# A change to a kernel

A Trainium2 kernel in raw Bass. Each change is traced through the code before it is run; then its result is given, and at the end why.

## The inputs

From the reference program:

~~~python
D_MODEL = 2048
BATCH = 1
SEQ = 256
DEPTH = 2
DEC_BATCH = 8
DEC_SEQ = 1
PAST_LEN = 2048
PAGE_SIZE = 128
N_A_LAYERS = DEPTH // 2
N_B_LAYERS = DEPTH - N_A_LAYERS
DN_HEAD_DIM = 128
DN_QK_HEADS = D_MODEL // 128
DN_V_HEADS = 2 * DN_QK_HEADS
DN_KEY_DIM = DN_QK_HEADS * DN_HEAD_DIM
DN_VAL_DIM = DN_V_HEADS * DN_HEAD_DIM
DN_CONV_DIM = 2 * DN_KEY_DIM + DN_VAL_DIM
DN_CONV_W = 4
DN_CHUNK = 64
DN_IN_DIM = DN_CONV_DIM + DN_VAL_DIM + 2 * DN_V_HEADS
SWA_HEAD_DIM = 64
SWA_HEADS = D_MODEL // SWA_HEAD_DIM
SWA_KV_HEADS = SWA_HEADS // 8
SWA_GROUP = SWA_HEADS // SWA_KV_HEADS
SWA_Q_DIM = SWA_HEADS * SWA_HEAD_DIM
SWA_KV_DIM = SWA_KV_HEADS * SWA_HEAD_DIM
WINDOW = 128
ATTN_SCALE = SWA_HEAD_DIM ** -0.5
REL_BUCKETS = 32
REL_MAX_DIST = 128
D_FF = -(-8 * D_MODEL // (3 * 256)) * 256
EPS = 1e-6
kernel_name = 'yoco_gated_deltanet_swa_sink_step'
_drawn_inputs = setup_inputs
def setup_inputs(seed: int = 0) -> dict:
    key = jax.random.key(seed)
    ks = jax.random.split(key, 24)
    def nrm(k, shape, scale):
        return jax.random.normal(k, shape, jnp.float32) * scale
    D = D_MODEL
    dt = jnp.exp(jax.random.uniform(ks[11], (N_A_LAYERS, DN_V_HEADS), jnp.float32,
                                    minval=math.log(1e-3), maxval=math.log(1e-1)))
    return {
        'x_prompt': nrm(ks[0], (BATCH, SEQ, D), 1.0),
        'x_sample': nrm(ks[1], (DEC_BATCH, DEC_SEQ, D), 1.0),
        'state_delta': nrm(ks[2], (N_A_LAYERS, DEC_BATCH, DN_V_HEADS, DN_HEAD_DIM, DN_HEAD_DIM), 0.05),
        'state_conv': nrm(ks[3], (N_A_LAYERS, DEC_BATCH, DN_CONV_W - 1, DN_CONV_DIM), 1.0),
        'cache_k_win': nrm(ks[4], (DEC_BATCH, WINDOW, SWA_KV_HEADS, SWA_HEAD_DIM), 1.0),
        'cache_v_win': nrm(ks[5], (DEC_BATCH, WINDOW, SWA_KV_HEADS, SWA_HEAD_DIM), 1.0),
        'norm_mix': 1.0 + nrm(ks[6], (DEPTH, D), 0.05),
        'norm_ffn': 1.0 + nrm(ks[7], (DEPTH, D), 0.05),
        'w_in_a': nrm(ks[8], (N_A_LAYERS, D, DN_IN_DIM), D ** -0.5),
        'conv_w_a': nrm(ks[9], (N_A_LAYERS, DN_CONV_W, DN_CONV_DIM), DN_CONV_W ** -0.5),
        'a_log': jnp.log(jax.random.uniform(ks[10], (N_A_LAYERS, DN_V_HEADS), jnp.float32, minval=1.0, maxval=16.0)),
        'dt_bias': dt + jnp.log(-jnp.expm1(-dt)),
        'gnorm_a': 1.0 + nrm(ks[12], (N_A_LAYERS, DN_HEAD_DIM), 0.05),
        'w_out_a': nrm(ks[13], (N_A_LAYERS, DN_VAL_DIM, D), DN_VAL_DIM ** -0.5),
        'norm_kv': 1.0 + nrm(ks[14], (D,), 0.05),
        'w_kv': nrm(ks[15], (D, 2 * SWA_KV_DIM), D ** -0.5),
        'w_q_b': nrm(ks[16], (N_B_LAYERS, D, SWA_Q_DIM), D ** -0.5),
        'w_o_b': nrm(ks[17], (N_B_LAYERS, SWA_Q_DIM, D), SWA_Q_DIM ** -0.5),
        'sinks': nrm(ks[18], (N_B_LAYERS, SWA_HEADS), 0.5),
        'rel_bias': nrm(ks[19], (REL_BUCKETS, SWA_HEADS), 0.5),
        'w_gate_up': nrm(ks[20], (DEPTH, D, 2 * D_FF), D ** -0.5),
        'w_down': nrm(ks[21], (DEPTH, D_FF, D), D_FF ** -0.5),
        'norm_final': 1.0 + nrm(ks[22], (D,), 0.05),
    }
def setup_inputs(seed=0):
    import zlib
    import numpy as np
    out = dict(_drawn_inputs(seed))
    spreads = {}
    factors = {'sinks': 6.522}
    for name, (base, spread) in spreads.items():
        noise = np.random.default_rng([zlib.crc32(name.encode()), seed]).standard_normal(out[name].shape)
        drawn = base * np.exp(spread * noise) if base else spread * noise
        out[name] = __import__('jax').numpy.asarray(drawn.astype(out[name].dtype))
    for name, factor in factors.items():
        out[name] = (out[name] * factor).astype(out[name].dtype)
    return out
~~~

## The kernel

This version passes the check below. Parts that the changes do not touch are left out, as marked.

~~~python
from contextlib import ExitStack
import concourse.bass as bass
import numpy as np
from concourse import mybir
ALU = mybir.AluOpType
ACT = mybir.ActivationFunctionType
AX = mybir.AxisListType
F32 = mybir.dt.float32
F32R = mybir.dt.float32r
ds = bass.ds
P = 128
HP = P // 2
# ... lines 13 to 47 left out
def yoco_step(nc, x_prompt, x_sample, state_delta, state_conv, cache_k, cache_v, norm_mix, norm_ffn,
# ... lines 49 to 71 left out
    UNIT = {"out": 2 * KT // 2, "q": 4, "o": KT // 2, "gu": KT // 2, "down": FT // 2, "kv": KT // 2}
# ... lines 73 to 88 left out
    def chunk(base, per, g, j):
        a, s = divmod(base + j, RAW)
        return (per // RAW) * g + a, s
# ... lines 92 to 96 left out
    with ctx:
# ... lines 98 to 103 left out
        bank = lower + [upper[:, i, :] for i in range(4)]
# ... lines 105 to 209 left out
        with low:
# ... lines 211 to 216 left out
            part = sb("part", [P, 4, T], F32, low)
# ... lines 218 to 259 left out
        w_used = sem("w_used")
# ... lines 261 to 364 left out
        at_brow = sem("at_brow")
        at_bst = sem("at_bst")
        sinks_in = sem("sinks_in")
        at_pe = sem("at_pe")
        k_out = sem("k_out")
        bias_in = sem("bias_in")
        dec_bias_in = sem("dec_bias_in")
        kwin_in = sem("kwin_in")
        vwin_in = sem("vwin_in")
        vrow_in = sem("vrow_in")
        key_last = sem("key_last")
        t_turned = sem("t_turned")
        t_copied = sem("t_copied")
        p_s = sem("p_s")
        p_add = sem("p_add")
        p_max = sem("p_max")
        p_exp = sem("p_exp")
        p_den = sem("p_den")
        p_norm = sem("p_norm")
        p_turn = sem("p_turn")
        p_copy = sem("p_copy")
        p_o = sem("p_o")
        p_hi = sem("p_hi")
        p_lo = sem("p_lo")
        d_q = sem("d_q")
        d_s = sem("d_s")
        d_soft = sem("d_soft")
        d_exp = sem("d_exp")
        d_norm = sem("d_norm")
        d_back = sem("d_back")
        d_pT = sem("d_pT")
        d_o = sem("d_o")
        d_hi = sem("d_hi")
        d_lo = sem("d_lo")
        y_stored = sem("y_stored")
        y_turned = sem("y_turned")
        y_part = sem("y_part")
        y_even = sem("y_even")
        y_odd = sem("y_odd")
        stored = sem("stored")
        def after(eng, s, value):
            if not isinstance(value, int) or value > 0:
                eng.wait_ge(s, value)
        def score(n):
            if n % 3 < 2:
                return scores_sb[:, n % 3, :, :]
            return f_pair[:, :, :].rearrange("p a n -> p (a n)")[:, 0:6 * WINDOW].rearrange("p (h k) -> p h k", h=2)
        def bc(ap, dim, n):
            shape = list(ap.shape)
            return ap.unsqueeze(dim).broadcast_to(shape[:dim] + [n] + shape[dim:])
        def split_hi(act, c):
            q, s = c
            act.wait_ge(w_landed[s], 32 * q + 32)
            after(act, w_used, 4 * q + (s - SPL + 1))
            nc.scalar.activation(w_hi[:, s % SPL, :], w_raw[:, s, :], ACT.Copy).then_inc(hi_ready, 1)
        def split_lo(eng, c):
            q, s = c
            ops = nc.gpsimd if eng is nc.gpsimd else nc.vector
            eng.wait_ge(hi_ready, 4 * q + (s + 1))
# ... lines 424 to 430 stand in the diff
            if ends is not None:
                pe.wait_ge(lo_ready, 4 * q + (s + 1))
                for n, (t, bk, xh, xl, first, last) in enumerate(tl):
                    nc.tensor.matmul(bank[bk][:, 0:T], high(t), xh, start=first, stop=False)
                    nc.tensor.matmul(bank[bk][:, 0:T], high(t), xl, start=False, stop=False)
                    m = nc.tensor.matmul(bank[bk][:, 0:T], low(t), xh, start=False, stop=last)
                    if last and n < len(tl) - 1:
                        m.then_inc(ends, 1)
                m.then_inc(w_used, 1)
# ... lines 440 to 446 stand in the diff
                pe.wait_ge(lo_ready, 4 * q + (s + 1))
                for t, bk, xh, xl, first, last in tl:
                    m = nc.tensor.matmul(bank[bk][:, 0:T], low(t), xh, start=False, stop=last)
                m.then_inc(w_used, 1)
        def load(sp, c, *halves):
            q, s = c
            if not (isinstance(q, int) and q == 0):
                after(sp, lo_ready, 4 * q + (s - RAW + 1))
                sp.wait_ge(masks_in_s, 16)
            for i, src in enumerate(halves):
                dst = w_raw[:, s, i * ELEMS // 2:(i + 1) * ELEMS // 2]
                sp.dma_start(dst.rearrange("p (k n) -> p k n", k=src.shape[1]), src).then_inc(w_landed[s], 16)
        def rows2(view, k, n, cols):
            return view[:, k:k + n // 2, cols], view[:, k + n // 2:k + n, cols]
        w_in_v = w_in[0].rearrange("(k p) n -> p k n", p=P)
        w_out_v = w_out[0].rearrange("(k p) n -> p k n", p=P)
        w_gu_v = [w_gate_up[l].rearrange("(k p) n -> p k n", p=P) for l in range(2)]
        w_down_v = [w_down[l].rearrange("(k p) n -> p k n", p=P) for l in range(2)]
        w_kv_v = w_kv.rearrange("(k p) n -> p k n", p=P)
        w_q_v = w_q[0].rearrange("(k p) n -> p k n", p=P)
        w_o_v = w_o[0].rearrange("(k p) n -> p k n", p=P)
        U_OUT = 2
        U_GU = [U_OUT + 4, 0]
        U_DOWN = [U_GU[0] + FT // 2, 0]
        U_KV = U_DOWN[0] + 4
        U_Q = U_KV + 1
        U_O = U_Q + 8
        U_GU[1] = U_O + 4
        U_DOWN[1] = U_GU[1] + FT // 2
        U_END = U_DOWN[1] + 4
        STAGE = {"ffn0": 0, "kv": 1, "mix1": 1, "ffn1": 2, "final": 3}
        GAIN = {"ffn0": 2, "kv": 4, "mix1": 1, "ffn1": 3}
        def split_count(which, n):
            return 1 + {"ffn0": n, "mix1": 4 + n if n < 3 else 11, "kv": 7 + n, "ffn1": 12 + n}[which]
        UNITS_SQUARED = [U_OUT, U_DOWN[0], U_O, U_DOWN[1]]
        UNITS_SPLIT = split_count("ffn1", 3)
        YPARTS = 4
        def y_bank(i):
            return bank[(3, 4, 5, 6, 7, 3, 4, 5)[i]]
        COPIES = 16 * 2 * NB
        assert HEADS == 2 * GROUPS and NB + 2 < GROUPS
        def root_act(act, k, bk=0):
            if k:
                nc.scalar.preload_act_table_set("natural_log_exp_and_others")
            nc.scalar.activation(rstd[:, :], bank[bk][:, 0:T], ACT.Ln, bias=bias_c[:, 0:1],
                                 scale=1.0 / D).then_inc(norm_ln, 1)
            act.wait_ge(norm_ln, k + 1)
            nc.scalar.activation(rstd[:, :], rstd[:, :], ACT.Exp, scale=-0.5).then_inc(norm_rstd, 1)
        def first_scale(dve, j):
            after(dve, norm_lo, j - 1)
            for t in (2 * j, 2 * j + 1):
                m = nc.vector.scalar_tensor_tensor((norm_h, norm_sq)[j % 2][:, t % 2, :], x_first[:, t, :],
                                                   gains[:, t:t + 1], rstd[:, :], ALU.mult, ALU.mult)
            m.then_inc(norm_scaled, 1)
        def first_hi(act, j):
            act.wait_ge(norm_scaled, j + 1)
            nc.scalar.activation(h_hi[:, 2 * j:2 * j + 2, :], (norm_h, norm_sq)[j % 2][:, :, :], ACT.Copy
                                 ).then_inc(norm_hi, 1)
        def first_lo(dve, j):
            dve.wait_ge(norm_hi, j + 1)
            nc.vector.tensor_tensor(h_lo[:, 2 * j:2 * j + 2, :], (norm_h, norm_sq)[j % 2][:, :, :],
                                    h_hi[:, 2 * j:2 * j + 2, :].bitcast(F32), ALU.subtract).then_inc(norm_lo, 1)
        def square_unit(act, k, n):
            act.wait_ge(u_read, n + (UNITS_SQUARED[k] + 1))
            after(act, part_ready, n + 4 * k)
            nc.scalar.activation(f_sq[:, :, :], x_res[:, 4 * n:4 * n + 4, :], ACT.Square).then_inc(unit_squared, 1)
        def part_unit(dve, k, n):
            dve.wait_ge(unit_squared, n + (4 * k + 1))
            nc.vector.tensor_tensor(f_sq[:, 0:2, :], f_sq[:, 0:2, :], f_sq[:, 2:4, :], ALU.add).then_inc(part_half, 1)
            if n == 0 or k == 3:
                dve.wait_ge(part_half, 7 * k + n + 1)
                nc.vector.tensor_tensor(part[:, n:n + 1, :], f_sq[:, 0:1, :], f_sq[:, 1:2, :], ALU.add
                                        ).then_inc(part_ready, 1)
            else:
# ... lines 521 to 523 left out
                nc.vector.tensor_tensor(part[:, 0:1, :], part[:, 0:1, :], f_sq[:, 0:1, :], ALU.add).then_inc(part_ready, 1)
        def norm_pe(pe, which, bk):
# ... lines 526 to 528 left out
            nc.tensor.matmul(bank[bk][:, 0:T], ones, part[:, 0, :], start=True, stop=True).then_inc(norm_added, 1)
        def norm_act(act, which, bk):
            k = STAGE[which]
            act.wait_ge(norm_added, k + 2)
            root_act(act, k + 1, bk)
# ... lines 534 to 552 left out
        def unit_act(act, k, n, slot):
            last = k == 1 and n == 3
            if slot == 0 and k < 3:
                hi_unit(act, "kv" if last else BEFORE[k], n)
# ... lines 557 to 563 left out
            elif slot == 2 and last:
                hi_unit(act, "mix1", 3)
        def unit_dve(dve, k, n, slot):
            last = k == 1 and n == 3
            if slot == 1 and k < 3:
                lo_unit(dve, "kv" if last else BEFORE[k], n)
            elif slot == 2:
                part_unit(dve, k, n)
            elif slot == 3 and last:
# ... lines 573 to 598 left out
        def act_after_delta(act):
            def columns(base, per, k, last=False, done=0):
                for j in range(done, 4 * per):
                    u, slot = divmod(j, per)
                    if not (last and j == 4 * per - 1):
# ... lines 604 to 620 left out
            def ffn(l):
                per = UNIT["gu"]
                def once(i, first=False):
                    for j in range(2 * per):
                        split_hi(act, chunk(C_GU[l], 2 * per, i, j + 1))
                        if first and j < 3:
                            unit_act(act, 2 * l, 3, j)
                        elif first and j == 5:
# ... lines 629 to 633 left out
                        elif j == per:
                            silu(l, 2 * i)
                        elif j == per + 2:
# ... lines 637 to 640 left out
                columns(C_DOWN[l], UNIT["down"], 2 * l + 1, last=l == 1)
# ... lines 642 to 746 left out
                            decode_hi(kv)
                            turned_out(2 * (i - 2) + 1)
                        elif i >= 2:
                            heads_hi(2 * (i - 2))
                    elif j == 2:
                        if i == 9:
                            heads_hi(2 * (i - 2) + 1)
                            continue
                        if i >= 2:
                            turned_out(2 * (i - 2) + 1)
                        exponentials(i - 1, 0)
                        if i >= 3 and odd:
                            decode_probs_out(kv)
                    elif i < 9:
                        if odd and i >= 3:
                            decode_hi(kv)
                        if i >= 2:
                            heads_hi(2 * (i - 2) + 1)
                        exponentials(i - 1, 1)
            columns(C_O, UNIT["o"], 2, done=8)
            act.wait_ge(stored, 16 * 5)
            ffn(1)
            act.wait_ge(part_ready, 15)
            for n in range(4):
                act.wait_ge(u_read, U_DOWN[1] + 4 + n)
                nc.scalar.activation(f_sq[:, n, :], x_res[:, KT - 4 + n, :], ACT.Square).then_inc(unit_squared, 1)
            for c in range(3):
                act.wait_ge(norm_added, 5 + c)
                n = 1 if c < 2 else NB
                nc.scalar.activation(y_root[:, c:c + n], bank[c][:, 0:n], ACT.Ln, bias=bias_c[:, 0:1], scale=1.0 / D
                                     ).then_inc(norm_ln, 1)
            act.wait_ge(norm_ln, 4 + 3)
            nc.scalar.activation(y_root[:, :], y_root[:, :], ACT.Exp, scale=-0.5).then_inc(norm_rstd, 1)
            act.wait_ge(norm_rstd, 5)
            for i in range(0, KT // 2, 2):
                act.wait_ge(y_turned, i + 1 + (i > 5))
                for b in range(NBLK):
                    m = nc.scalar.activation(y_tok[:, b, 2 * P * i:2 * P * (i + 1)], y_bank(i)[:, 2 * P * b:2 * P * (b + 1)],
                                             ACT.Copy, scale=y_root[:, b:b + 1])
                m.then_inc(y_even, 1)
                if i == 4:
                    act.wait_ge(y_turned, 7)
                    nc.scalar.activation(y_dec[:, :], bank[0][:, P:2 * P], ACT.Copy).then_inc(y_even, 1)
            act.wait_ge(y_even, 4)
            act.dma_start(y_sample.rearrange("b o (t c) -> (b o t) c", c=P), y_dec[:, :]).then_inc(y_stored, 16)
            act.wait_ge(y_stored, 16 * (YPARTS + 1) + COPIES)
            act.wait_ge(stored, 16 * 5)
        def pe_after_delta(pe):
            def columns(base, per, U0, xh, xl, at_end=None, done=0, ends=None):
                def once(i, done=0):
                    for j in range(done, 2 * per):
                        u, k = j // per, 2 * (j % per)
                        if j % per == 0:
                            pe.wait_ge(u_read, 2 * i + (U0 + u - 1))
                        if at_end and j == per - 1:
                            pe.wait_ge(*at_end)
                        b = 4 * (u % 2)
                        order = [(kk, n) for kk in range(2) for n in range(4)]
                        if ends is not None and j % per == per - 1:
                            order = [(kk, n) for n in range(4) for kk in range(2)]
                        tiles(pe, chunk(base, 2 * per, i, j),
                              [(4 * kk + n, b + n, xh[:, k + kk, :], xl[:, k + kk, :], k + kk == 0,
                                k + kk == 2 * per - 1) for kk, n in order], None, ends if j % per == per - 1 else None)
                once(0, done)
                once(1)
            def ffn(l):
                def once(i, first=False):
                    for j in range(2 * UNIT["gu"]):
                        u, k = j // UNIT["gu"], 2 * (j % UNIT["gu"])
                        if first and j == 5:
                            norm_pe(pe, f"ffn{l}", 4)
                        if k == 0:
                            pe.wait_ge(u_read, 2 * i + (U_GU[l] + u - 1))
                        if first and j == UNIT["gu"]:
                            pe.wait_ge(norm_ln, 2 * l + 2)
                        if first and j in (0, 2, 4, 6):
                            pe.wait_ge(unit_lo, split_count(f"ffn{l}", j // 2))
                        tiles(pe, chunk(C_GU[l], 2 * UNIT["gu"], i, j),
                              [(4 * (n // 2) + 2 * kk + n % 2, 4 * u + n, h_hi[:, k + kk, :], h_lo[:, k + kk, :], k + kk == 0,
                                k + kk == KT - 1) for kk in range(2) for n in range(4)])
                once(0, True)
                with pe.Fori(1, FT // 4) as i:
                    once(i)
                pe.wait_ge(f_lo, FT // 2 * (l + 1) - 1)
                columns(C_DOWN[l], UNIT["down"], U_DOWN[l], a_hi, a_lo, at_end=(f_lo, FT // 2 * (l + 1)),
                        ends=y_part if l == 1 else None)
            columns(C_OUT, UNIT["out"], U_OUT, o_hi, o_lo, at_end=(head_done, GROUPS), done=12)
            ffn(0)
            for j in range(UNIT["kv"]):
                if j == 0:
                    pe.wait_ge(u_read, U_KV - 1)
                elif j == 5:
                    norm_pe(pe, "kv", 4)
                if j % 2 == 0:
                    pe.wait_ge(unit_lo, split_count("kv", j // 2))
                tiles(pe, chunk(C_KV, RAW, 0, j),
                      [(4 * kk + n, n, ao_hi[:, 2 * j + kk, :], ao_lo[:, 2 * j + kk, :], 2 * j + kk == 0,
                        2 * j + kk == KT - 1) for kk in range(2) for n in range(4)])
            def tokens(h):
                if h == 0:
                    pe.wait_ge(rows_spread, 1)
                    for b in range(2):
                        nc.tensor.transpose(bank[5][:, b * P:(b + 1) * P], rstd[:, b * P:(b + 1) * P], ident)
                    for k in range(2):
                        m = nc.tensor.transpose(bank[5][:, (2 + k) * P:(3 + k) * P], rs_dec[:, 4 * k:4 * k + 4, :], ident)
                    m.then_inc(cols_turned, 1)
                elif h == 2:
                    pe.wait_ge(u_read, U_Q)
                    for j in range(4):
                        m = nc.tensor.transpose(bank[4][0:NB, j * P:(j + 1) * P], kvT[:, j, NP:T], ident)
                elif h == 3:
                    pe.wait_ge(cols_out, 2)
                    for j in range(4):
                        m = nc.tensor.transpose(bank[5][:, j * P:(j + 1) * P], kvT[:, j, P:2 * P], ident)
                    m.then_inc(t_turned, 1)
                    for j in range(2):
                        m = nc.tensor.transpose(bank[0][:, j * P:(j + 1) * P], kvT[:, 2 + j, 0:P], ident)
                elif h >= 4:
                    b = 2 * (h - 4)
                    if h == 4:
                        pe.wait_ge(kwin_in, 32)
                    else:
                        pe.wait_ge(t_copied, (0, 1, 3, 4)[h - 4])
                    w = WINDOW - 1
                    for n in range(4):
# ... lines 872 to 938 left out
                for b in range(NB):
                    for h in range(2):
                        m = nc.tensor.matmul(out[HD * h:HD * (h + 1), :, b], v_win[:, b, kv, :], pdT[:, b, :, h],
                                             start=True, stop=True)
                m.then_inc(d_o, 1)
            def attention(i, h):
                kv, odd, n = (i - 2) // 2, i % 2, 2 * (i - 2)
                if i == 0:
                    tokens(h)
                elif i == 9:
                    if h == 0:
                        turn_probs(n)
                    elif h == 1:
                        values(n)
                    elif h == 2:
                        decode_back(kv)
                    elif h == 3:
                        decode_values(kv)
                        turn_probs(n + 1)
                    elif h == 4:
                        values(n + 1)
                elif h == 0 and i >= 2:
                    turn_probs(n)
                elif h == 1:
                    scores(n + 2)
                elif h == 2 and i >= 2:
                    values(n)
                elif h == 3:
                    scores(n + 3)
                elif h == 4 and i >= 2:
                    turn_probs(n + 1)
                elif h == 5 and i >= 2:
                    decode_back(kv) if odd and i >= 3 else decode_scores(kv) if not odd else None
                elif h == 6 and i >= 2:
                    if odd and i >= 3:
                        decode_values(kv)
                    values(n + 1)
            for i in range(8):
                for j in range(4):
                    c = chunk(C_Q, RAW, 0, 4 * i + j)
                    if j == 0:
                        pe.wait_ge(u_read, U_Q + i - 1)
                    if i == 0:
                        pe.wait_ge(unit_lo, split_count("mix1", j))
                    tl = [(2 * kk + n, (2 * (i % 2) if i else 6) + n, h_hi[:, 4 * j + kk, :], h_lo[:, 4 * j + kk, :],
                           j + kk == 0, 4 * j + kk == KT - 1) for kk in range(4) for n in range(2)]
                    attention(i, 2 * j)
                    tiles(pe, c, tl, 0)
                    attention(i, 2 * j + 1)
                    tiles(pe, c, tl, 1)
            for j in range(8):
                c = chunk(C_O, RAW, 0, j)
                order = [(0, 0), (0, 1), (1, 0), (1, 1), (0, 2), (0, 3), (1, 2), (1, 3)] if j == 0 else [
                    (kk, n) for kk in range(2) for n in range(4)]
                tl = [(4 * kk + n, n, ao_hi[:, 2 * j + kk, :], ao_lo[:, 2 * j + kk, :], j + kk == 0,
                       2 * j + kk == KT - 1) for kk, n in order]
                attention(8 + j // 4, 2 * (j % 4))
                pe.wait_ge(d_lo, j // 2 + 1)
                pe.wait_ge(p_lo, 2 * j + (2 if j == 0 else 1))
                if j == 0:
                    pe.wait_ge(u_read, U_O - 1)
                tiles(pe, c, tl, 0)
                attention(8 + j // 4, 2 * (j % 4) + 1)
                if j == 0:
                    pe.wait_ge(u_read, U_O)
                pe.wait_ge(p_lo, 2 * j + 2)
                tiles(pe, c, tl, 1)
            columns(C_O, UNIT["o"], U_O, ao_hi, ao_lo, done=8)
            ffn(1)
            def turn_pair(i):
                for b in range(NBLK):
                    for t in range(2):
                        at = (2 * b + t) * P
                        m = nc.tensor.transpose(y_bank(i)[:, at:at + P], x_res[:, 2 * i + t, b * P:(b + 1) * P], ident)
                m.then_inc(y_turned, 1)
            def token_sums(squares, first, last):
                for c in range(3):
                    if c < 2:
                        m = nc.tensor.matmul(bank[c][:, 0:1], squares[:, c * P:(c + 1) * P], ones[:, 0:1], start=first,
                                             stop=last)
                    else:
                        m = nc.tensor.matmul(bank[c][:, 0:NB], ones, squares[:, NP:T], start=first, stop=last)
                    if last:
                        m.then_inc(norm_added, 1)
            pe.wait_ge(u_read, U_DOWN[1] + 3)
            pe.wait_ge(part_half, 26)
            token_sums(part[:, 0, :], True, False)
            for n in range(4):
                pe.wait_ge(unit_squared, 16 + n)
                token_sums(f_sq[:, n, :], False, n == 3)
            pe.wait_ge(unit_hi, UNITS_SPLIT + 3)
            for i in range(4):
                turn_pair(i)
            turn_pair(4)
            pe.wait_ge(y_even, 1)
            turn_pair(5)
            pe.wait_ge(unit_lo, UNITS_SPLIT + 5)
            nc.tensor.transpose(bank[0][:, P:2 * P], y_gd[:, :, :].rearrange("p b t -> p (b t)"), ident).then_inc(y_turned, 1)
            pe.wait_ge(y_odd, 1)
            turn_pair(6)
            pe.wait_ge(y_even, 2)
            turn_pair(7)
        block = ctx.enter_context(nc.Block())
        w_in_n = w_in.shape[2]
        delta_s_v = delta_s[0].rearrange("b h k v -> k h b v")
        state_v = state_delta[0].rearrange("b h k v -> k h b v")
        delta_p_v = delta_p[0, 0].rearrange("h k v -> k h v")
        def state_out(eng, G):
            eng.wait_ge(outer_dve, 16 * G + 16)
            eng.wait_ge(masks_in_s, 16)
            for h in range(2):
                eng.dma_start(delta_s_v[:, ds(2 * G + h, 1), :, :], s_dec[:, h:h + 1, :, :]).then_inc(s_stored, 16)
            eng.wait_ge(seq_dve, 7 * G + 7)
            eng.wait_ge(masks_in_s, 16)
            eng.dma_start(delta_p_v[:, ds(2 * G, 2), :], S2[:, :, :]).then_inc(prompt_state_stored, 16)
        def conv_rows_out(eng, G):
            eng.wait_ge(st_copied, G + 1)
            eng.wait_ge(masks_in_s, 16)
            for t, col in ((0, G * P), (1, G * P + D), (2, G * 2 * P + 2 * D), (3, G * 2 * P + (2 * D + P))):
                r = t * (3 + NB)
                eng.dma_start(conv_p[0, 0, :, ds(col, P)], strow[r:r + 3, :]).then_inc(st_stored, 16)
                eng.dma_start(conv_s[0, :, 2, ds(col, P)], strow[r + 3:r + 3 + NB, :]).then_inc(st_stored, 16)
        def decay_rows_in(eng, G):
            after(eng, et_exp, 3 * G)
            eng.wait_ge(masks_in_s, 16)
            eng.dma_start(gcb[:, :, :], gc_dram[ds(2 * G, 2), :].unsqueeze(0).broadcast_to([P, 2, NP])
                          ).then_inc(gc_landed, 16)
        def state_back(eng, G):
# ... lines 1067 to 1071 left out
        def _(sp):
# ... lines 1073 to 1096 left out
            def group_weights(g, first=False, second=False, cached=False):
                for j in range(2 if first else 0, 12):
                    c, u, k = first_chunk(j) if first else chunk(C_IN, 12, g, j), j // 4, 4 * (j % 4)
# ... lines 1100 to 1103 left out
                    if first and j == 3:
# ... lines 1105 to 1107 left out
                    if j == 10 and not first:
                        bias_spread(g - 1)
                    if j == 4 and not first:
                        decay_rows_in(sp, g)
                    if j == 4 and not first and not second:
                        state_out(sp, g - 2)
                    if j == 6 and not first:
                        conv_rows_out(sp, g - 1)
                    if j == 8 and not first:
                        state_back(sp, g - 1)
            group_weights(0, first=True)
# ... lines 1119 to 1123 left out
            def columns(base, per, view):
                with sp.Fori(0, 2) as i:
                    for j in range(2 * per):
                        u, k = j // per, 2 * (j % per)
                        load(sp, chunk(base, 2 * per, i, j), *rows2(view, k, 2, ds(i * 1024 + u * 512, 512)))
# ... lines 1129 to 1199 left out
        def _(pool):
# ... lines 1201 to 1273 left out
            def turn(g, G):
                for j in range(12):
                    if G is not None:
# ... lines 1277 to 1284 left out
                    if g is not None:
# ... lines 1286 to 1299 left out
        def _(act):
# ... lines 1301 to 1375 left out
            def unit_copy(g, u, odd):
                first = isinstance(g, int) and g == 0 and u == 0
                act.wait_ge(w_used, 5 if first else 12 * g + (C_IN + 4 * (u + 1)))
# ... lines 1379 to 1403 left out
            def silu_qk(g, G):
                act.wait_ge(conv_out, 2 * g + 1)
                if G is not None:
# ... lines 1407 to 1509 left out
            def turn(g, G, last, odd):
                for j in range(12):
                    if j in (2, 8) and G is not None:
                        step(G, 2 * j)
                    split_hi(act, chunk(C_IN, 12, g, j + 1) if g is not None else chunk(C_OUT, RAW, 0, j + 1))
                    if g is not None and j in (4, 8):
                        unit_copy(g, j // 4 - 1, odd)
                    for n in (2 * j, 2 * j + 1):
                        if G is not None and n not in (4, 16):
                            step(G, n)
                        if n == 18 and g is not None:
                            silu_qk(g, G)
                        elif n == 19:
                            if G is not None:
                                silu_z(G)
                                decode_out(G)
                            if g is not None:
                                square_qk(g)
                        elif n == 20:
                            if g is not None:
# ... lines 1530 to 1532 left out
                        if g is not None:
                            early(g, n)
                        if n == 0 and g is None:
                            unit_copy(G, 2, 1 - odd)
                            tail_hi(last)
                        elif n == 0:
                            if last is not None:
                                tail_hi(last)
                            if G is not None:
# ... lines 1542 to 1578 left out
        def _(pe):
# ... lines 1580 to 1659 left out
            def step(G, n):
                inv = lambda s, k: pe.wait_ge(s, (9 if s is inv_act else 15) * G + k)
# ... lines 1662 to 1788 left out
                    nc.tensor.matmul(B[1][:, 0:2 * P], gather, kq_rows[:, :, :], start=True, stop=True).then_inc(dec_pe, 1)
                elif n == 19:
                    pe.wait_ge(seq_dve, 7 * G + 5)
                    pe.wait_ge(qdec_ready, G + 1)
                    for h in range(2):
                        out = B[2][:, h * NP + P:(h + 1) * NP]
                        nc.tensor.matmul(out, S1[:, h, :], qdec[:, h, :], start=True, stop=False)
                        m = nc.tensor.matmul(out, vn[:, h, :], intraT[:, 2 * h + 1, :], start=False, stop=True)
                    m.then_inc(seq_pe, 1)
                    pe.wait_ge(seq_dve, 7 * G + 6)
                    nc.tensor.matmul(B[3][:, 0:2 * P], ktok[:, 1, :], vn2[:, :, :], start=True,
                                     stop=True).then_inc(seq_pe, 1)
                    pe.wait_ge(dec_dve, 11 * G + 10)
                    for h in range(2):
                        m = nc.tensor.matmul(B[1][:, h * NB:(h + 1) * NB], dec_d[:, h, :], dec_sel[:, h, :],
                                             start=True, stop=True)
                    m.then_inc(dec_pe, 1)
                elif n == 21:
                    pe.wait_ge(kmask_ready, G + 1)
                    pe.wait_ge(dec_dve, 11 * G + 11)
                    pe.wait_ge(seq_act, 2 * G + 2)
                    outer(0).then_inc(outer_pe, 1)
                    pe.wait_ge(seq_dve, 7 * G + 7)
                    outer(1).then_inc(outer_pe, 1)
                elif n == 22:
                    pe.wait_ge(outer_dve, 16 * G + 4)
                    outer(2).then_inc(outer_pe, 1)
                elif n == 23:
                    pe.wait_ge(outer_dve, 16 * G + 8)
                    outer(3).then_inc(outer_pe, 1)
                    pe.wait_ge(on_sq, G + 1)
                    pe.wait_ge(rn_ln, 2 * min(G + 1, GROUPS - 1) + 2)
                    for i in range(2):
                        m = nc.tensor.matmul(B[i][:, 0:T], ones, sqn[:, i, :], start=True, stop=True)
                    m.then_inc(on_ss, 1)
            def early(g, G):
                pe.wait_ge(sq_ready, g + 1)
                if G is not None:
                    pe.wait_ge(dec_act, 2 * G + 2)
                    pe.wait_ge(seq_dve, 7 * G + 5)
                for i in range(2):
                    m = nc.tensor.matmul(B[i][:, 0:T], ones, qk_sq[:, i, :], start=True, stop=True)
                m.then_inc(ss_ready, 1)
            def turn(g, G):
                for j in range(12):
                    u, k = j // 4, 4 * (j % 4)
                    if g is not None and j == 11:
                        early(g, G)
                    if G is not None:
                        step(G, 2 * j)
                    if g is None:
                        pe.wait_ge(head_done, j + 1)
                        tl = [(4 * kk + n, n, o_hi[:, 2 * j + kk, :], o_lo[:, 2 * j + kk, :], j + kk == 0, False)
                              for h in range(2) for kk in range(2) for n in (2 * h, 2 * h + 1)]
                        c = chunk(C_OUT, RAW, 0, j)
                    else:
                        if j % 4 == 0:
                            after(pe, unit_copied, 3 * g + u - 1)
                        pair = 2 * ((3 * g + u) % 2)
# ... lines 1848 to 1859 stand in the diff
                    if j == 4:
                        pe.wait_ge(prev_copied, 2)
                    elif j == 8:
                        pe.wait_ge(unit_copied, 1)
                    if 7 <= j < 10:
                        write_gates(j - 7)
                    pair = 2 * (u % 2)
                    tl = [(2 * kk + n if u else 4 * n + kk, pair + n, h_hi[:, k + kk, :], h_lo[:, k + kk, :],
# ... lines 1868 to 1877 stand in the diff
                                                 8 * b + t == KT - 1) for t in range(8)])
                pe.wait_ge(ba_act, 13)
                early(0, None)
            first_turn()
            for g in range(1, GROUPS):
                turn(g, g - 1)
            turn(None, GROUPS - 1)
            pe_after_delta(pe)
        @block.vector
        def _(dve):
            tt, ts, stt = nc.vector.tensor_tensor, nc.vector.tensor_scalar, nc.vector.scalar_tensor_tensor
            for u in range(3):
                dve.wait_ge(x_squared, u + 1)
                tt(sq_first[:, 0:2, :], sq_first[:, 0:2, :], sq_first[:, 2:4, :], ALU.add).then_inc(x_half, 1)
                dve.wait_ge(x_half, u + 1)
                tt(part_first[:, u, :], sq_first[:, 0, :], sq_first[:, 1, :], ALU.add).then_inc(x_part, 1)
            dve.wait_ge(x_squared, 4)
            tt(sq_first[:, 0, :], sq_first[:, 0, :], sq_first[:, 1, :], ALU.add).then_inc(x_half, 1)
            dve.wait_ge(x_half, 4)
            tt(sq_first[:, 0, :], sq_first[:, 0, :], sq_first[:, 2, :], ALU.add).then_inc(x_half, 1)
            dve.wait_ge(x_half, 5)
            dve.wait_ge(x_squared, 5)
            tt(part_first[:, 3, :], sq_first[:, 0, :], sq_first[:, 3, :], ALU.add).then_inc(x_part, 1)
            dve.wait_ge(aux_copied, 2)
            for t, sel in enumerate((slice(0, KT), slice(KT, 2 * KT), slice(2 * KT, CT, 2), slice(2 * KT + 1, CT, 2))):
                m = nc.vector.tensor_copy(convw[:, :, t, :], cw_n[:, :, sel].rearrange("p j g -> p g j"))
            m.then_inc(prev_dve, 1)
            split_lo(dve, first_chunk(0))
            dve.wait_ge(norm_rstd, 1)
            for j in range(4):
                first_scale(dve, 2 * j)
                first_scale(dve, 2 * j + 1)
                first_lo(dve, 2 * j)
                first_lo(dve, 2 * j + 1)
                split_lo(dve, divmod(j + 1, RAW))
                if j == 3:
                    dve.wait_ge(at_pe, 1)
                    tt(brow[:, :], bank[7][0:HEADS, 0:3 * WINDOW], buckets[:, 3 * WINDOW:6 * WINDOW], ALU.add
                       ).then_inc(at_brow, 1)
            split_lo(dve, first_ba(1))
            def conv_state(n):
                if n == 0:
                    dve.wait_ge(prev_copied, 4)
                    tap = cw_n[:, 0:3, :].rearrange("p j t -> p t j").unsqueeze(2).broadcast_to([P, CT, NB, 3])
                    tt(pc[:, :, :, :], scT[:, :, :, :], tap, ALU.mult).then_inc(prev_dve, 1)
                else:
                    dve.wait_ge(prev_dve, 2)
                    for t in range(2):
                        nc.vector.tensor_reduce(prevconv[:, :, t, :], pc[:, t * KT:(t + 1) * KT, :, :], AX.X, ALU.add)
                    nc.vector.tensor_reduce(prevconv[:, :, 2:4, :], pc[:, 2 * KT:CT, :, :].rearrange(
                        "p (g t) b r -> p g t b r", t=2), AX.X, ALU.add).then_inc(prev_dve, 2)
            def write_gates(n):
                if n == 0:
                    dve.wait_ge(ba_act, 1)
                    ts(ba[:, 3, :], ba[:, 0, :], 1.0, None, ALU.add).then_inc(ba_dve, 1)
                    dve.wait_ge(ba_dve, 1)
                    nc.vector.reciprocal(ba[:, 1, :], ba[:, 3, :]).then_inc(ba_dve, 1)
                    dve.wait_ge(ba_act, 3)
                    ts(ba[:, 2, :], ba[:, 2, :], hcol[:, 1:2], None, ALU.add).then_inc(ba_dve, 1)
# ... lines 1937 to 2000 left out
            def step(G, n):
# ... lines 2002 to 2025 left out
                elif 4 <= n <= 13 and n != 9:
                    got = lambda k: dve.wait_ge(inv_pe, 13 * G + k)
                    own = lambda k: dve.wait_ge(inv_dve, 15 * G + k)
# ... lines 2029 to 2055 left out
                    elif n == 10:
                        got(9)
                        tt(twos(Um), twos(Um), pair01, ALU.subtract).then_inc(inv_dve, 1)
                        own(10)
# ... lines 2060 to 2070 left out
                    elif n == 13:
                        own(13)
# ... lines 2073 to 2135 left out
            def turn(g, G, last):
                for j in range(12):
                    for n in (2 * j, 2 * j + 1):
                        if n < 2 and last is not None:
                            tail(last, n)
                        if n == 22:
                            split_lo(dve, chunk(C_IN, 12, g, j + 1) if g is not None else chunk(C_OUT, RAW, 0, j + 1))
                        if G is not None:
                            step(G, n)
                        if n % 2 == 0 and n < 22:
                            split_lo(dve, chunk(C_IN, 12, g, j + 1) if g is not None else chunk(C_OUT, RAW, 0, j + 1))
                        if g is not None:
# ... lines 2148 to 2183 left out
            def add_unit(base, per, u):
                dve.wait_ge(w_used, base + per * (u + 1))
# ... lines 2186 to 2189 left out
            def add_columns(base, per, k, last=False, done=0):
                for j in range(done, 4 * per):
                    u, slot = divmod(j, per)
                    if k in (1, 3) and j == 0:
                        scaled_gate(k // 2, FT // 2 - 1, 1)
                    if not (last and j == 4 * per - 1):
# ... lines 2196 to 2204 left out
                    if k == 3 and u == 3 and slot in (4, 6):
                        dve.wait_ge(*((part_ready, 15) if slot == 4 else (part_half, 25)))
                        tt(part[:, 0, :], part[:, 0, :], part[:, slot // 2 - 1, :], ALU.add).then_inc(part_half, 1)
                    if k == 1 and u == 3 and 18 <= slot < 21:
                        lo_unit(dve, "kv", slot - 18)
                    if slot == per - 1:
                        if k == 0:
                            dve.wait_ge(x_back, 16 * (u + 1))
                        if not last or u < 3 or k < 3:
                            add_unit(base, per, u)
# ... lines 2215 to 2232 left out
            def ffn(l):
                per = UNIT["gu"]
                def once(i, first=False):
                    for j in range(2 * per):
                        if j == 0 and not first:
                            scaled_gate(l, 2 * i - 1, 1)
                        elif j == per:
                            if first:
                                dve.wait_ge(norm_rstd, 2 * l + 2)
                            scaled_gate(l, 2 * i, 0)
                        split_lo(dve, chunk(C_GU[l], 2 * per, i, j + 1))
                        if first and j < 3:
# ... lines 2245 to 2251 left out
                        elif j == per:
                            scaled_up(0)
                        elif j == per + 1:
                            hidden(l, 2 * i)
                        elif j == per + 2:
# ... lines 2257 to 2260 left out
                add_columns(C_DOWN[l], UNIT["down"], 2 * l + 1, last=l == 1)
# ... lines 2262 to 2431 left out
~~~

## The check

Each version is built for the chip and then run in the instruction-level simulator with its race detector on. The run must end, and the outputs must be finite and agree with the reference within bounds. A version can fail by a data race, a semaphore race, a deadlock, NaN or inf, wrong values, a read of memory that it has not written, or a refusal by the build. The simulator fills memory that was never written with NaN and refuses most reads of bytes that still belong to an earlier tile. The race detector takes semaphore waits and drains, with what follows from them, as order. Queue order serves between TensorE's matmuls and transposes, except in the row-tile case below; on another engine it does not order a compute instruction's write after an earlier compute instruction's read, whatever the distance. It also counts as data races, when nothing orders them, two engines on one PSUM bank and 32-partition quadrant, reads included; two matmuls from different row tiles of one tiling mode into one bank and quadrant; and two Pool instructions in which different Q7 cores both read or both write the same 16 partitions, the cores being counted from each operand's start partition. A wait on an engine's compute instruction covers its earlier compute instructions. Most reads of SBUF or PSUM bytes last written under another tensor's name are refused, padding included.

## Change 1, to the kernel above

~~~diff
--- before.py
+++ after.py
@@ -424,7 +424,7 @@
             after(eng, w_used, 4 * q + (s - SPL + 1))
             ops.tensor_tensor(w_lo[:, s % SPL, :], w_raw[:, s, :], w_hi[:, s % SPL, :].bitcast(F32),
                                     ALU.subtract).then_inc(lo_ready, 1)
-        def tiles(pe, c, tl, part=None, ends=None):
+        def tiles(pe, c, tl, part=None, cut=6, ends=None):
             q, s = c
             high = lambda t: w_hi[:, s % SPL, t * P:(t + 1) * P]
             low = lambda t: w_lo[:, s % SPL, t * P:(t + 1) * P]
@@ -440,7 +440,7 @@
                 return
             if part in (None, 0):
                 pe.wait_ge(hi_ready, 4 * q + (s + 1))
-            for t, bk, xh, xl, first, last in tl if part is None else tl[4 * part:4 * part + 4]:
+            for t, bk, xh, xl, first, last in tl if part is None else tl[:cut] if part == 0 else tl[cut:]:
                 nc.tensor.matmul(bank[bk][:, 0:T], high(t), xh, start=first, stop=False)
                 nc.tensor.matmul(bank[bk][:, 0:T], high(t), xl, start=False, stop=False)
             if part in (None, 1):
@@ -1848,12 +1848,13 @@
                         tl = [(2 * kk + n if u else 4 * n + kk, pair + n, h_hi[:, k + kk, :], h_lo[:, k + kk, :],
                                k + kk == 0, k + kk == KT - 1) for kk in range(4) for n in range(2)]
                         c = chunk(C_IN, 12, g, j)
-                    tiles(pe, c, tl, 0)
+                    cut = 4 if g is None and j == 0 else 6
+                    tiles(pe, c, tl, 0, cut)
                     if G is not None:
                         step(G, 2 * j + 1)
                     if g is None and j == 0:
                         pe.wait_ge(unit_copied, 3 * GROUPS)
-                    tiles(pe, c, tl, 1)
+                    tiles(pe, c, tl, 1, cut)
             def first_turn():
                 for j in range(12):
                     u, k, c = j // 4, 4 * (j % 4), first_chunk(j)
@@ -1868,10 +1869,10 @@
                            k + kk == 0, k + kk == KT - 1) for kk in range(4) for n in range(2)]
                     if j < 4:
                         pe.wait_ge(norm_lo, 2 * j + 1)
-                    tiles(pe, c, tl, 0)
+                    tiles(pe, c, tl, 0, 4)
                     if j < 4:
                         pe.wait_ge(norm_lo, 2 * j + 2)
-                    tiles(pe, c, tl, 1)
+                    tiles(pe, c, tl, 1, 4)
                     if j in (1, 3):
                         b = j // 2
                         tiles(pe, first_ba(b), [(t, 6, h_hi[:, 8 * b + t, :], h_lo[:, 8 * b + t, :], b + t == 0,
~~~

### Trace

1. Hunks in order.
 - Hunk 1: `tiles(pe, c, tl, part=None, ends=None)` becomes `tiles(pe, c, tl, part=None, cut=6, ends=None)`. `ends` moves from the fifth positional slot to the sixth. It carries the semaphore `y_part`.
 - Hunk 2: the two halves of a chunk's high-weight matmuls were `tl[0:4]` and `tl[4:8]`. They are now `tl[:cut]` and `tl[cut:]`, six and two by default. This touches every caller that passes part 0 or 1, whatever banks its list names.
 - Hunk 3: in `turn`, `cut` is 4 for `g is None and j == 0`, else 6.
 - Hunk 4: in `first_turn`, both halves pass 4.

2. Coverage: is every tile still issued once? The lists with a part have eight entries (4 kk × 2 n, 2 kk × 4 n, or 2·2·2). `[:6]` and `[6:]` cover all eight, and so do `[:4]` and `[4:]`. The two calls of a pair always agree on cut. The low pass in part 1 still iterates over all of `tl`, after `pe.wait_ge(lo_ready, ...)`, and its last matmul gives `w_used`. Counts of `w_used` stay the same.

3. `first_turn`: for j < 4 the second half waits `norm_lo >= 2*j+2`, because entries 4..7 use kk = 2, 3. With cut 4, part 0 reads h tiles 4j and 4j+1, covered by `norm_lo >= 2*j+1` (`first_lo` writes two tiles per increment). It behaves as before.

4. `turn` with g given: for j = 0, 4, 8 the wait `after(pe, unit_copied, 3*g+u-1)` stands before part 0, and no wait of the chunk's own stands between the halves, only `step(G, 2*j+1)`. Tiles 4 and 5 are kk = 2, n = 0, 1: banks `pair`, `pair+1`, already opened by tiles 0 and 1 of the chunk at k = 0. Their h tiles were split before `early` of group 0. They need only `hi_ready`, waited at the top of part 0. Moving them ahead of the step on the same PE queue is closed by that wait and by `unit_copied`.

5. `turn(None, ...)`, j = 0: the list is banks 0, 1 for h = 0, then banks 2, 3 for h = 1, and `pe.wait_ge(unit_copied, 3*GROUPS)` between the halves guards banks 2, 3. cut = 4 keeps all bank-2, 3 tiles behind it. For j = 1, cut = 6 puts (0, bank 2), (0, bank 3) in part 0, but the wait has passed earlier on the same queue. `head_done >= j+1` covers both o tiles 2j and 2j+1. Clean.

6. Other callers with a part and no cut: the Q loop and the O loop in `pe_after_delta`. Q loop: `u_read >= U_Q+i-1` and `unit_lo` stand before part 0; between the halves is only `attention(i, 2*j+1)`. Tiles 4 and 5 are kk = 2 on the same two banks and the same already-split h tiles. At i = 0 the banks are 6 and 7, while the printed `tokens` lines for h up to 3 use 5, 4 and 0. No moved wait is crossed here.

7. O loop, j = 0. The order is `[(0,0),(0,1),(1,0),(1,1),(0,2),(0,3),(1,2),(1,3)]`, so tiles 0..3 are banks 0, 1 and tiles 4..7 are banks 2, 3. Part 0 stands behind `u_read >= U_O - 1`, part 1 behind `u_read >= U_O`. U_O = U_Q + 8. Q unit i uses banks 2*(i%2) and the next, so unit 7 uses banks 2, 3. Unit i waits `U_Q+i-1`, which means unit i-2 has been read; by that counting U_O - 1 means units up to 6 are read and U_O means unit 7 is read. With cut 6, tiles 4 and 5, (kk 0, bank 2) and (kk 0, bank 3), go into part 0 with `start=True`. PE overwrites unit 7 in banks 2 and 3 while only U_O - 1 has been waited for.

8. Could another wait order that read? Before part 0 stand `attention(8, 0)` = `turn_probs(12)`, `d_lo >= 1` and `p_lo >= 2`. The last two are values from the first heads and say nothing about unit 7. The waits in `turn_probs` are left out, so whether a late DVE result for head pair 12 implies the read cannot be seen. The Trainium skill's PSUM page says TensorE writing a bank and quadrant that VectorE or ScalarE is accessing is a collision, with nothing in hardware arbitrating it.

9. O loop, j = 7, is a second place for the same fault, independent of step 8. The order is kk outer, n inner: tiles 0..3 use `ao_hi/ao_lo[:, 2j]`, tiles 4..7 use `[:, 2j+1]`. The waits are `p_lo >= 2j+1` before part 0 and `p_lo >= 2j+2` before part 1. With cut 6, tiles 4 and 5 (kk = 1, n = 0, 1) read tile 2j+1 after only the first. At j = 3 tile 7 is long finished in practice. At j = 7 tile 15 is read at `p_lo >= 15`.
 - PE issues `values(15)` at i = 9, h = 4, which is j = 6; its result must then go through `heads_hi(15)` on ACT and the low split that `p_lo` counts.
 - `d_lo >= 4` belongs to decode group 3, whose `decode_values` was issued at j = 5, earlier than `values(15)`.
 - `hi_ready` for chunk 7 comes from ACT, but it carries no visible order after the low write of tile 15.
 - `lo_ready` is waited only in part 1.
 So the matmul `high(t), xl` reads `ao_lo[:, 15, :]` with no printed wait on its writer. That is an unordered read against a write.

10. Positional arguments. `columns` ends its call with `None, ends if j % per == per - 1 else None)`. Part is None and the fifth positional value is now `cut`, so `ends` inside `tiles` stays None. `cut` is unused when part is None, so nothing raises. For l = 1, `ends=y_part` was to give increments through `m.then_inc(ends, 1)`; that branch is never taken now. No other printed line increments `y_part`. Its waits lie in left-out lines; `add_unit` is skipped for `last`, u = 3, k = 3, which suggests the final unit's banks are awaited one by one on it. If so, that engine would wait for ever in the last down projection.

11. Other callers: ffn gate/up, kv and `first_ba` pass neither part nor ends in the printed text. They are unchanged.

12. Ranking. The O projection comes before layer 1's down projection in every engine's program. The lost guards at j = 0 (banks 2, 3) and at j = 7 (`ao_lo` tile 15) are met before the lost `y_part` increments can stop anything. The race detector works on missing order, so it does not need unlucky timing. The forecast is a data race in the O loop, with a hang on `y_part` behind it.

Verdict before the run: it fails with a data race (chance of passing: 2 in 100).

### Result

The version failed with a data race.

~~~text
PsumBankConflict: PSUM bank conflict (core 0): Activation READ(bank2) and the earlier PE WRITE(bank2) both use PSUM bank 2, partitions 0-31, and nothing orders them: the earlier instruction is PE instruction #16137 and engine Activation is only synchronized with PE instructions through #16121.
Prior Instruction I-21026 :  PE Matmult out=[dt.float32@bank2_set:[[512, 128], [1, 264]]] in=[dt.float32r@ao_lo_set:[[4224, 128], [1, 264]], dt.float32r@w_hi_set+256:[[2048, 128], [1, 128]]] start_tensor_calc=False stop_tensor_calc=False tile_size=(128, 128) tile_position=(0, 0) 
Current Instruction I-5611 : ACT Activation wait:S[w_used]>=562 out=[dt.float32@qT_set+3696:[[4224, 128], [1, 264]]] in=[dt.float32@bank2_set:[[512, 128], [1, 264]], 0, 1, 0] func=ActivationFunctionType.Copy 
~~~

## Trying a fix

Step 7 found it: PE #16137 is the `ao_lo` matmul of O tile (0, 2), writing bank 2 while ACT, synchronized through #16121, still reads Q unit 7 into `qT_set`. The O loop needs cut 4; step 9's `p_lo` guard and step 10's `ends` slot need mending too.

~~~diff
--- before.py
+++ after.py
@@ -807,5 +807,5 @@
                         tiles(pe, chunk(base, 2 * per, i, j),
                               [(4 * kk + n, b + n, xh[:, k + kk, :], xl[:, k + kk, :], k + kk == 0,
-                                k + kk == 2 * per - 1) for kk, n in order], None, ends if j % per == per - 1 else None)
+                                k + kk == 2 * per - 1) for kk, n in order], None, ends=ends if j % per == per - 1 else None)
                 once(0, done)
                 once(1)
@@ -998,10 +998,10 @@
                 if j == 0:
                     pe.wait_ge(u_read, U_O - 1)
-                tiles(pe, c, tl, 0)
+                tiles(pe, c, tl, 0, 4)
                 attention(8 + j // 4, 2 * (j % 4) + 1)
                 if j == 0:
                     pe.wait_ge(u_read, U_O)
                 pe.wait_ge(p_lo, 2 * j + 2)
-                tiles(pe, c, tl, 1)
+                tiles(pe, c, tl, 1, 4)
             columns(C_O, UNIT["o"], U_O, ao_hi, ao_lo, done=8)
             ffn(1)
~~~

With cut 4 the O loop again places banks 2 and 3 behind `u_read >= U_O`, and each odd `ao` tile behind `p_lo >= 2 * j + 2`. The keyword returns `y_part` to `ends`, so its increments come back. The input projection, the later output chunks and the Q loop keep the six-two split, where no printed wait is crossed. The remaining risk is a left-out caller that passes `ends` by position, or a left-out bank use in `attention`; both look unlikely. Chance of passing: 91 in 100.

The patched version passed the check.

The run confirms the three edits together; the patched version was not run on a chip. The patch cures the fault and gives up the six-two split in the O loop. The forecast's "The input projection" is too wide: `first_turn` keeps four-four. "no printed wait is crossed" is false: in `turn` the moved tiles pass waits inside `step`, and in the Q loop at i = 0, j = 1 they pass `pe.wait_ge(cols_out, 2)` in `tokens`; those waits guard other work. No run tested the `p_lo` or `ends` repair alone.

## Why change 1 failed

The rule is the check's: two engines on one bank and quadrant must be ordered, reads included. Before the change, `tl[4 * part:4 * part + 4]` kept every tile of banks 2 and 3 in the O loop behind `u_read >= U_O`. The default `cut=6` moved tiles (0, 2) and (0, 3) of j = 0 ahead of that wait.

A chip could give wrong results too: where the two accesses overlap in time, the Trainium skill's PSUM page reports PSUM_COLLISION and wrong reads. If the preceding matmul, `start=True`, runs before the copy, it replaces unit 7's queries in bank 2.

The trace in hindsight. The forecast of a data race was right, and step 7 decided it. Its words "Q unit i uses banks 2*(i%2)" are false for i = 0, where `if i else 6` gives banks 6 and 7; unit 7, the one that matters, does use 2 and 3.

The result settles step 8's doubt: nothing ordered ACT's copy against the moved matmul.

Step 9's second race was not shown by the run, which reported the fault at j = 0. The patched version lacks it, since for j > 0 the first four tiles hold only kk = 0. Its words on `hi_ready` rest on left-out ACT code.

Step 10's lost `y_part` increments follow from the printed call; the hang rests on left-out waits and was not run. The patched version passes `ends` by keyword, so it lacks this fault.

To carry over. When a shared helper's split point changes through a default, list every caller that places a wait between the halves and check which tiles cross it. Where the new parameter is inserted before an existing one, also check the callers that pass by position.
